# A change to a kernel

A Trainium2 kernel in raw Bass. Each change is traced through the code before it is run; then its result is given, and at the end why.

## The inputs

From the reference program:

~~~python
D_MODEL = 1024
BATCH = 1
SEQ = 256
DEPTH = 2
SB_HEAD_DIM = 64
SB_HEADS = D_MODEL // 128
SB_WIDTH = SB_HEADS * SB_HEAD_DIM
SB_BLOCK = 128
SSM_GROUP = 16
SSM_WIDTH = D_MODEL // 4
SSM_GROUPS = SSM_WIDTH // SSM_GROUP
SSM_STATE = 64
SSM_DT_MIN = 1e-3
SSM_DT_MAX = 1e-1
SSM_MAX_RE = -1e-4
CONV_WIDTH = D_MODEL // 4
CONV_K = 3
N_BRANCH = 3
IN_SIZES = (SB_WIDTH, SB_WIDTH, SB_WIDTH, SSM_WIDTH, CONV_WIDTH, CONV_WIDTH, CONV_WIDTH, N_BRANCH * D_MODEL)
IN_COLS = sum(IN_SIZES)
IN_SPLITS = [sum(IN_SIZES[:i + 1]) for i in range(len(IN_SIZES) - 1)]
FF_DIM = 7 * D_MODEL // 2
N_EXPERTS = 8
TOP_K = 2
N_DENSE = (DEPTH + 1) // 2
N_MOE = DEPTH // 2
EPS = 1e-6
kernel_name = 'hybrid_sb_s5_shortconv_moe_trunk'
~~~

The reference program's inputs, by name, type and shape:

~~~text
x: float32 [1, 256, 1024]
norm_mix: float32 [2, 1024]
w_in: float32 [2, 1024, 5632]
ssm_lambda_re: float32 [2, 16, 64]
ssm_lambda_im: float32 [2, 16, 64]
ssm_log_dt: float32 [2, 16]
ssm_b_re: float32 [2, 16, 64, 16]
ssm_b_im: float32 [2, 16, 64, 16]
ssm_c_re: float32 [2, 16, 16, 64]
ssm_c_im: float32 [2, 16, 16, 64]
ssm_d: float32 [2, 256]
ssm_w_glu: float32 [2, 256, 256]
conv_w: float32 [2, 3, 256]
w_br_a: float32 [2, 512, 1024]
w_br_b: float32 [2, 256, 1024]
w_br_c: float32 [2, 256, 1024]
w_out: float32 [2, 1024, 1024]
norm_ffn: float32 [2, 1024]
dense_w_gate: float32 [1, 1024, 3584]
dense_w_up: float32 [1, 1024, 3584]
dense_w_down: float32 [1, 3584, 1024]
moe_w_router: float32 [1, 1024, 8]
moe_w_gate: float32 [1, 8, 1024, 3584]
moe_w_up: float32 [1, 8, 1024, 3584]
moe_w_down: float32 [1, 8, 3584, 1024]
final_norm: float32 [1024]
~~~

## The kernel

This version passes the check below. Parts that the changes do not touch are left out, as marked.

~~~python
import math
import concourse.bass as bass
from concourse import mybir
from contextlib import ExitStack
def trunk_kernel(nc, x, gain_mix, w_in, lam_re, lam_im, log_dt, b_re, b_im, c_re, c_im, ssm_d, w_glu,
                 conv_w, w_br_a, w_br_b, w_br_c, w_out, gain_ffn, dense_gate, dense_up, dense_down,
                 w_router, moe_gate, moe_up, moe_down, gain_final, out):
    F32 = mybir.dt.float32
    F32R = mybir.dt.float32r
    I32 = mybir.dt.int32
    BF16 = mybir.dt.bfloat16
    ALU = mybir.AluOpType
    ACT = mybir.ActivationFunctionType
    AX = mybir.AxisListType
    P = 128
    L = x.shape[0]
    D = x.shape[1]
    DEPTH = w_in.shape[0]
    KT = D // P
    TT = L // P
# ... lines 21 to 34 left out
    NE = w_router.shape[2]
    SLOTS = 96
    ROUNDS = -(-L // SLOTS)
    CAND = ROUNDS * NE
# ... lines 39 to 45 left out
    GU = D // UC
# ... lines 47 to 50 left out
    for c in range(NHC):
        DENSE += [f"G{c}", f"U{c}"] + ([f"D{c - 1}"] if c else [])
    DENSE += [f"D{NHC - 1}"]
    GRP = 32
    NG = SLOTS // GRP
    NSET = 2
    HW = FF // NSET
    CHUNK = HW // 4
    FTILES = HW // P
    HALF_UNITS = 8
# ... lines 61 to 66 stand in the diff
    BLOCKS = item_blocks(0)[:-1]
    for i in range(1, UNROLLED):
        gu, d = item_blocks(i)[:4], item_blocks(i)[4:]
        BLOCKS += gu[:2] + [("d", 1, i - 1)] + gu[2:] + d[:1]
    BLOCKS += [("d", 1, UNROLLED - 1)] + item_blocks(UNROLLED)
    LOOP_AT = len(BLOCKS) - 6
    assert LOOP_AT % 2 == 0
    def units_in(kind):
        return HALF_UNITS if kind == "gu" else D_UNITS
    def uses_in(kind):
        return HALF_UNITS // 2 if kind == "gu" else D_UNITS
    def span_of(kind, u):
        size = HW if kind == "gu" else UW
        return u * size, u * size + size
    FULL_AT, USED_AT, full, used = [], [], [[0] * HALF_UNITS for h in range(2)], 0
    for n, b in enumerate(BLOCKS):
# ... lines 83 to 86 left out
        USED_AT.append(used)
        used += uses_in(b[0])
    BLOCK_AT = {b: n for n, b in enumerate(BLOCKS)}
    FULL_STEP = [FULL_AT[LOOP_AT + 4 + h][u] - FULL_AT[LOOP_AT - 2 + h][u] if u < D_UNITS else 2
                 for h in range(2) for u in range(HALF_UNITS)]
    assert USED_AT[LOOP_AT] == UNROLLED * USED
    def used_through(n, u):
        return USED_AT[n] + (u // 2 if BLOCKS[n][0] == "gu" else u) + 1
    def freed_at(n, u):
        lo, hi = span_of(BLOCKS[n][0], u)
        kind = BLOCKS[n - 2][0]
        return max(used_through(n - 2, v) for v in range(units_in(kind))
                   if span_of(kind, v)[0] < hi and lo < span_of(kind, v)[1])
    OUT_COLS = D // 2
# ... lines 101 to 106 stand in the diff
    SPLIT = [u for u in STREAM if not u[1].startswith("br")]
    assert STREAM[-RING:] == SPLIT[-RING:] and CW == UC
    S0 = len(SPLIT)
    AHEAD = 3
    GATE_OF = {"A": 0, "B": 1, "C": 2}
    def mixer_source(l, name):
        n = int(name[-1])
        if name[:-1] in ("q", "k", "v"):
            return cols(w_in[l], QW * "qkv".index(name[0]) + UC * n)
        if name[:-1] in ("u", "h", "b", "c"):
            return cols(w_in[l], 3 * QW + CW * "uhbc".index(name[0]))
        if name[0] == "g":
            return cols(w_in[l], GATE0 + GATE_OF[name[1]] * D + UC * n)
# ... lines 120 to 163 left out
    assert NE % 2 == 0
    INDEX = {g: n for n, g in enumerate(GROUPS)}
# ... lines 166 to 170 left out
    XQ = D // 4
# ... lines 172 to 174 left out
    with ctx:
        def sb(name, shape, dt=F32):
            return ctx.enter_context(nc.sbuf_tensor(name, shape, dt))
        def sem(name):
            return ctx.enter_context(nc.semaphore(name))
# ... lines 180 to 198 left out
        slot_no = sb("slot_no", [P, SLOTS])
# ... lines 200 to 213 left out
        def carve(n):
            at[0] += n
            assert at[0] <= ARENA, at[0]
            return arena[:, at[0] - n:at[0]]
# ... lines 218 to 234 left out
        MERGED_AT = at[0]
        merged = carve(KT * L).rearrange("p (t n) -> p t n", n=L)
        xnT = merged
        x_in = arena[:, 0:TT * D].rearrange("p (t n) -> p t n", n=D)
# ... lines 239 to 243 left out
        EW = NG * CHUNK
        esilu = carve(EW).rearrange("p (g n) -> p g n", g=NG)
        erow = carve(EW)
        xe = carve(KT * 2 * SLOTS).rearrange("p (k n) -> p k n", n=2 * SLOTS)
        eh = carve(NSET * EW).rearrange("p (b f n) -> p b f n", b=NSET, n=SLOTS)
        XC4 = D // 4
        x_rows = carve(NG * XC4)
        h_tok = carve(TT * D).rearrange("p (t n) -> p t n", n=D)
        xn_tok = carve(TT * D).rearrange("p (t n) -> p t n", n=D)
        y_out = arena[:, MERGED_AT:MERGED_AT + D]
        y_odd = arena[:, MERGED_AT + D:MERGED_AT + D + OUT_COLS]
        pick = carve(TT * SLOTS).rearrange("p (t n) -> p t n", n=SLOTS)
        g_row = carve(D)
        rank = carve(TT * NE).rearrange("p (t n) -> p t n", n=NE)
        later = carve(TT * NE).rearrange("p (t n) -> p t n", n=NE)
        block_no = carve(NE)
        dest = carve(2 * TT).rearrange("p (c t) -> p c t", t=TT)
        ends = carve(2 * TT).rearrange("p (c t) -> p c t", t=TT)
# ... lines 262 to 267 left out
        best = carve(2 * TT).rearrange("p (c t) -> p c t", t=TT)
        scores = carve(L)
        token_rstd = carve(TT)
        order = carve(TT * NE).rearrange("p (t n) -> p t n", n=NE)
        stat = carve(TT * 8).rearrange("p (t n) -> p t n", n=8)
        XC = CAND - NE
        active = carve(XC)
        place = carve(XC)
        value = carve(XC)
# ... lines 277 to 282 stand in the diff
        quarter_at = carve(2 * TT * 4).rearrange("p (c t q) -> p c t q", t=TT, q=4)
        sumsq = carve(2 * TT).rearrange("p (t c) -> p t c", c=2)
        first_half = carve(TT)
        from_last = carve(2 * TT).rearrange("p (c t) -> p c t", t=TT)
        in_last = carve(2 * TT).rearrange("p (c t) -> p c t", t=TT)
        last_share = carve(TT)
        last_base = carve(1)
        sel = carve(TT * P)
        assert at[0] <= MERGED_AT
# ... lines 292 to 302 left out
        items = sb("items", [P, CAND + 3], I32)
# ... lines 304 to 306 left out
        y_late = hT[:, :, :].rearrange("p k n -> p (k n)").rearrange("p (t n) -> p t n", n=D)
        acc = ctx.enter_context(nc.psum_tensor("acc", [P, 4, 512], F32))
        ssm_y = ctx.enter_context(nc.psum_tensor("ssm_y", [P, CT, L], F32))
        work = ctx.enter_context(nc.psum_tensor("work", [P, WB, 512], F32))
        attn_z = acc[:, :, 0:AW]
        gate_banks = [acc[:, 2, :], acc[:, 3, :], ssm_y[:, :, :].rearrange("p t n -> p (t n)")]
        up_banks = [work[:, g, :] for g in range(NG)]
        picked_banks = [acc[:, 2, :], acc[:, 3, :], work[:, 1, :], work[:, 2, :]]
# ... lines 315 to 378 left out
        unit_used = sem("unit_used")
        silu_set = sem("silu_set")
        erow_ready = sem("erow_ready")
        eh_ready = sem("eh_ready")
# ... lines 383 to 391 left out
        y_left = sem("y_left")
        y_moved = sem("y_moved")
# ... lines 394 to 399 left out
        y_high = sem("y_high")
        y_low = sem("y_low")
        y_stored = sem("y_stored")
# ... lines 403 to 411 left out
        items_ready = sem("items_ready")
# ... lines 413 to 494 left out
        def _(sp):
# ... lines 496 to 499 left out
            for n, (l, name) in enumerate(STREAM):
                if n == 1:
                    sp.wait_ge(params_loaded, 16 * PARAMS)
                if name in ("gC0", "gB0"):
                    if name == "gB0":
                        sp.wait_ge(work_done, Group((l, "gC", KT - 1)).done)
                    elif l:
                        sp.wait_ge(work_done, Group((l - 1, "gB", KT - 1)).done)
                    w = w_br_c[l] if name == "gC0" else w_br_b[l]
                    sp.dma_start(unit_view(br_slot[:, :], "br"), rows(w)).then_inc(br_full, 16)
                if n >= RING:
                    old_l, old = STREAM[n - RING]
                    if old[:2] == "br":
                        sp.wait_ge(work_done, Group((old_l, "g" + old[2], KT - 1)).done)
                    else:
                        sp.wait_ge(lo_ready, SPLIT.index((old_l, old)) + 1)
                if name[0] in "GUD":
                    c = int(name[1:])
                    src = {"G": dense_gate, "U": dense_up, "D": dense_down}[name[0]][0]
                    src = rows(src[UC * c:UC * c + UC, :]) if name[0] == "D" else cols(src, UC * c)
                else:
                    src = mixer_source(l, name)
                sp.dma_start(unit_view(ring[:, n % RING, :], name), src).then_inc(slot_full[n % RING], 16)
            def load_unit(n, u, e, first_item=False):
                kind, which = BLOCKS[n][:2]
                src = moe_down if kind == "d" else (moe_gate, moe_up)[u % 2]
                w = (src[0, e:e + 1, :, :] if isinstance(e, int) else src[0, bass.ds(e, 1), :, :])
                w = w.rearrange("a k n -> (a k) n")
                if kind == "d":
                    w = w[HW * which:HW * which + HW, :].rearrange("(p f) n -> p f n", f=FTILES)[:, 2 * u:2 * u + 2, :]
                else:
                    k = BLOCKS[n][3] * (KT // 2) + u // 2
                    cols_of = slice(HW * which, HW * which + HW)
# ... lines 533 to 536 left out
                sp.dma_start(moe_view(n, u), w).then_inc(moe_full[n % 2 * HALF_UNITS + u], 16)
            def load_rows(i, c):
                if not isinstance(i, int) or i > 1:
                    sp.wait_ge(xe_ready, i - 1)
                else:
                    sp.wait_ge(routed_stored, 16 * 2 * TT * 4)
                blocks = routed_quarters.rearrange("(c p g) n -> c p (g n)", p=P, g=NG)
                block = (blocks[c:c + 1, :, :] if isinstance(c, int) else blocks[bass.ds(c, 1), :, :])
                sp.dma_start(x_rows, block.rearrange("a p n -> (a p) n")).then_inc(x_rows_loaded, 16)
            def store_rows(i, c):
                sp.wait_ge(y_high, i + 1)
                sp.wait_ge(y_low, i + 1)
                block = (routed[c * SLOTS:c * SLOTS + SLOTS, :] if isinstance(c, int) else
                         routed.rearrange("(c s) d -> c s d", s=SLOTS)[bass.ds(c, 1), :, :]
                         .rearrange("a s d -> (a s) d"))
                sp.dma_start(block, y_out[0:SLOTS, :]).then_inc(y_stored, 16)
            def load_block(n, e, waited=0, shift=0):
                for u in range(units_in(BLOCKS[n][0])):
                    if freed_at(n, u) > waited:
                        waited = freed_at(n, u)
                        sp.wait_ge(unit_used, shift + waited)
                    load_unit(n, u, e, BLOCKS[n][2] == 0)
                return waited
            for u in range(HALF_UNITS):
                lo, hi = span_of("gu", u)
                behind = max(m for m in range(RING)
                             if (len(STREAM) + m) % RING in range(lo // UW, (hi - 1) // UW + 1))
                sp.wait_ge(lo_ready, S0 + behind - RING + 1)
                load_unit(0, u, 0, True)
            sp.wait_ge(work_done, Group((DEPTH - 1, "gB", KT - 1)).done)
            sp.wait_ge(work_done, Group((DEPTH - 1, "wo", KT - 1)).done)
# ... lines 568 to 589 stand in the diff
                    c = sp.value_load(items[0:1, bass.ds(i, 1)], min_val=0, max_val=CAND - 1)
                    new = sp.value_load(items[0:1, bass.ds(i + 1, 1)], min_val=0, max_val=CAND - 1)
                    for n in range(LOOP_AT, LOOP_AT + 6):
                        load_block(n, c % NE, 0, (i - UNROLLED) * USED)
                        if n == LOOP_AT + 2:
                            load_rows(i + 1, new)
                        if n == LOOP_AT + 3:
                            store_rows(i - 1, old)
            for n in range(2 * TT):
                t, lo = n // 2, n % 2 * OUT_COLS
                sp.wait_ge(rows_ready, n + 1)
                sp.dma_start(out[t * P:t * P + P, lo:lo + OUT_COLS], out_tile[:, t, lo:lo + OUT_COLS])\
                    .then_inc(out_stored, 16)
            sp.wait_ge(out_stored, 16 * 2 * TT)
        @block.tensor
        def _(pe):
# ... lines 606 to 623 left out
            def accumulate(out_ap, pairs, start=True, stop=True, shared=False):
                for n, (a, b) in enumerate(pairs):
                    last = nc.tensor.matmul(out_ap, a, b, start=start and n == 0,
                                            stop=stop and n == len(pairs) - 1, skip_group_check=shared)
                return last
            def idle_products(n):
                for i in range(n):
                    nc.tensor.matmul(ssm_y[:, 0, 0:P], neg_ones[:, :], ident[:, :], start=True, stop=True,
                                     skip_group_check=True)
# ... lines 633 to 882 left out
            def turn_residual(t):
                for q in range(4):
                    last = nc.tensor.transpose(acc[:, t, q * P:q * P + P],
# ... lines 886 to 911 left out
            def gather_half(half):
                bank = begin(Group(("gather0", half)))
                for q in range(HALF):
                    d = (half * HALF + q) * P
                    last = accumulate(bank[:, q * SLOTS:q * SLOTS + SLOTS],
                                      [(xn_tok[:, t, d:d + P], pick[:, t, 0:SLOTS]) for t in range(TT)])
# ... lines 918 to 922 left out
            def unit(n, u, i):
                sem_no = n % 2 * HALF_UNITS + u
                if isinstance(i, int):
                    pe.wait_ge(moe_full[sem_no], 16 * FULL_AT[n][u])
                else:
                    pe.wait_ge(moe_full[sem_no], i * (16 * FULL_STEP[sem_no])
                               + 16 * (FULL_AT[n][u] - UNROLLED * FULL_STEP[sem_no]))
                return moe_view(n, u)
            def block_of(kind, which, i, part):
                key = (kind, which, i if isinstance(i, int) else UNROLLED)
                return BLOCK_AT[key + (part,) if kind == "gu" else key]
            def gate_up(which, i, first_slot):
                for k in range(KT):
                    n = block_of("gu", which, i, k // (KT // 2))
                    u = k % (KT // 2) * 2
                    for kind, banks in enumerate((gate_banks, up_banks)):
# ... lines 939 to 949 stand in the diff
                                last = nc.tensor.matmul(banks[g][GRP * q:GRP * q + GRP, 0:CHUNK], x,
                                                        w[:, q * CHUNK:q * CHUNK + CHUNK],
                                                        start=k == 0, stop=k == KT - 1, skip_group_check=True)
                    last.then_inc(unit_used, 1)
            def down(which, i):
                pe.wait_ge(eh_ready, i * NSET + (which + 1))
# ... lines 956 to 973 stand in the diff
            gate_up(0, 0, 0)
            for t in (0, 1):
                turn_residual(t)
            gate_up(1, 0, 0)
            pe.wait_ge(h_tok_ready, 2 * TT)
            down(0, 0)
            for i in range(1, UNROLLED):
                pe.wait_ge(xe_ready, i)
                gate_up(0, i, i % 2 * SLOTS)
                down(1, i - 1)
                gate_up(1, i, i % 2 * SLOTS)
                down(0, i)
            down(1, UNROLLED - 1)
            pe.wait_ge(share_ready, 1)
            for t in range(TT):
                last = nc.tensor.transpose(work[0:SLOTS, 0, t * P:t * P + P], pick[:, t, :], ident[:, :])
            last.then_inc(sel_turned, 1)
            pe.wait_ge(items_ready, 1)
            n_items = pe.value_load(items[0:1, CAND + 1:CAND + 2], min_val=NE, max_val=CAND)
            with pe.Fori(UNROLLED, n_items) as i:
                pe.wait_ge(xe_ready, i)
                for which in range(NSET):
                    gate_up(which, i, UNROLLED % 2 * SLOTS)
                for which in range(NSET):
                    down(which, i)
            for half in range(2):
                if half == 0:
                    pe.wait_ge(y_left, n_items)
                else:
                    pe.wait_ge(y_high, n_items)
                    pe.wait_ge(y_low, n_items)
                for t in range(TT):
                    nc.tensor.matmul(picked_banks[half * TT + t], sel[0:SLOTS, t * P:t * P + P],
                                     y_out[0:SLOTS, half * OUT_COLS:half * OUT_COLS + OUT_COLS],
                                     start=True, stop=True).then_inc(picked, 1)
        @block.scalar
        def _(act):
            chain = [0]
            def link(ins):
                chain[0] += 1
                ins.then_inc(act_chain, 1)
                act.wait_ge(act_chain, chain[0])
# ... lines 1016 to 1020 left out
            for par in range(2):
                src = log_dt[par:par + 1].rearrange("q l j -> q (l j)").to_broadcast([P // 2, DEPTH * SJ])
# ... lines 1023 to 1029 left out
            def split(s):
# ... lines 1031 to 1034 left out
                nc.scalar.activation(parts[:, s % PARTS, 0, :], ring[:, n % RING, :], ACT.Copy)\
                    .then_inc(hi_ready, 1)
            splits = Splitter(split)
            def x_high(src, source, value):
                for k in range(KT):
                    act.wait_ge(source, value(k))
                    nc.scalar.activation(x_parts[0][:, k, :], src[:, k, :], ACT.Copy).then_inc(xs_hi_ready, 1)
            def square(l, part, k):
# ... lines 1043 to 1047 left out
            def dense_x_high(k):
# ... lines 1049 to 1053 left out
                nc.scalar.activation(x_parts[0][:, k, :], xnT[:, k, :], ACT.Copy).then_inc(xs_hi_ready, 1)
# ... lines 1055 to 1077 left out
            for l in range(DEPTH):
# ... lines 1079 to 1083 left out
                for kind, t in STEPS:
# ... lines 1085 to 1088 left out
                    if kind == "q":
                        bank = arrived(Group((l, kind, t)))
                        nc.scalar.activation(qT[:, 2 * t:2 * t + 2, :].rearrange("p t n -> p (t n)"), bank[:, :],
                                             ACT.Copy, scale=SCALE).then_inc(q_ready, 1)
# ... lines 1093 to 1130 left out
                    elif kind == "wo":
                        if t == 0:
                            act.preload_act_table_set("natural_log_exp_and_others")
                        elif l == 0 and t == KT - 1:
                            for k in range(KT):
                                dense_x_high(k)
                            square(l, 1, KT - 2)
                        else:
                            square(l, 1, t - 1)
                square(l, 1, KT - 1)
                if l:
                    root_mean_square(l, 1)
                else:
                    act.wait_ge(zeros_ready, 1)
                    act.dma_start(routed.rearrange("(n p) d -> p n d", p=P),
                                  zeros.unsqueeze(1).to_broadcast([P, CAND * SLOTS // P, D]))\
                        .then_inc(routed_cleared, 16)
                    def hidden_high(n):
# ... lines 1149 to 1152 left out
                        nc.scalar.activation(h_parts[:, c % 2, 0, f, :], hid[:, n % 2, :], ACT.Copy)\
                            .then_inc(hid_hi_ready, 1)
                    for c in range(NHC):
# ... lines 1156 to 1169 left out
                        if c:
                            splits.upto(0, f"D{c - 1}")
                    hidden_high(DENSE_TILES - 1)
                    act.preload_act_table_set("natural_log_exp_and_others")
                    splits.upto(0, f"D{NHC - 1}")
            act.dma_start(g_row, gain_final[0:1, :].to_broadcast([P, D])).then_inc(row_loaded, 16)
            act.wait_ge(rstd_ready, 2 * DEPTH)
            for t in range(2 * TT):
                bank = arrived(Group(("tok", t)))
                nc.scalar.activation(xn_tok[:, t // 2, (t % 2) * 512:(t % 2) * 512 + 512], bank[:, :], ACT.Copy,
# ... lines 1180 to 1184 left out
            def keep_residual(n, t):
                act.wait_ge(h_turned, n + 1)
                nc.scalar.activation(h_tok[:, t // 2, (t % 2) * 512:(t % 2) * 512 + 512], acc[:, t, :], ACT.Copy)\
# ... lines 1188 to 1190 left out
            def move_half(g):
                bank = arrived(g)
                nc.scalar.activation(xe[:, 0:HALF, 0:SLOTS],
                                     bank[:, 0:HALF * SLOTS].rearrange("p (t n) -> p t n", n=SLOTS),
                                     ACT.Copy).then_inc(xe_act, 1)
            move_half(Group(("gather0", 0)))
            def silu_gates(which, i):
                n = BLOCK_AT["gu", which, i if isinstance(i, int) else UNROLLED, 1]
                done = USED_AT[n] + uses_in("gu")
                if isinstance(i, int):
                    act.wait_ge(unit_used, done)
# ... lines 1202 to 1209 stand in the diff
                done = USED_AT[n] + uses_in("d")
                if isinstance(i, int):
                    act.wait_ge(unit_used, done)
                else:
                    act.wait_ge(unit_used, i * USED + (done - UNROLLED * USED))
# ... lines 1215 to 1220 stand in the diff
            act.preload_act_table(ACT.Silu)
            for i in range(UNROLLED):
                silu_gates(0, i)
                if i == 0:
                    for n, t in ((2, 0), (3, 1)):
                        keep_residual(n, t)
                else:
                    rows_high(i - 1)
                silu_gates(1, i)
            rows_high(UNROLLED - 1)
            act.wait_ge(items_ready, 1)
            n_items = act.value_load(items[0:1, CAND + 1:CAND + 2], min_val=NE, max_val=CAND)
            with act.Fori(UNROLLED, n_items) as i:
                for which in range(NSET):
                    silu_gates(which, i)
                rows_high(i)
            act.preload_act_table_set("natural_log_exp_and_others")
            for half in range(2):
                lo = half * OUT_COLS
                for t in range(TT):
                    act.wait_ge(h_summed, half * TT + t + 1)
                    nc.scalar.activation(xn_tok[:, t, lo:lo + OUT_COLS], h_tok[:, t, lo:lo + OUT_COLS], ACT.Square,
                                         accum_out=sumsq[:, t, half:half + 1]).then_inc(square_halves, 1)
                    act.wait_ge(square_halves, half * TT + t + 1)
                    if half == 0:
                        link(nc.scalar.activation(first_half[:, t:t + 1], sumsq[:, t, 0:1], ACT.Identity,
                                                  bias=bias[:, 0:1], scale=1.0 / D))
                    else:
                        link(nc.scalar.activation(sumsq[:, t, 1:2], sumsq[:, t, 1:2], ACT.Ln,
                                                  bias=first_half[:, t:t + 1], scale=1.0 / D))
# ... lines 1251 to 1253 left out
        def _(dve):
            chain = [0]
            def link(ins):
                chain[0] += 1
                ins.then_inc(dve_chain, 1)
                dve.wait_ge(dve_chain, chain[0])
# ... lines 1260 to 1262 left out
            tt, ts, stt = nc.vector.tensor_tensor, nc.vector.tensor_scalar, nc.vector.scalar_tensor_tensor
# ... lines 1264 to 1267 left out
            def split(s):
                n = STREAM.index(SPLIT[s])
                dve.wait_ge(hi_ready, s + 1)
                tt(parts[:, s % PARTS, 1, :], ring[:, n % RING, :], parts[:, s % PARTS, 0, :].bitcast(F32),
                   ALU.subtract).then_inc(lo_ready, 1)
            splits = Splitter(split)
            def x_rest(event, src, k):
                dve.wait_ge(xs_hi_ready, event * KT + k + 1)
                tt(x_parts[1][:, k, :], src[:, k, :], x_parts[0][:, k, :].bitcast(F32), ALU.subtract)\
# ... lines 1277 to 1305 left out
            ts(upright, upright, -1.0, math.pi / 2, ALU.mult, ALU.add).then_inc(angle_ready, 1)
# ... lines 1307 to 1368 left out
            for l in range(DEPTH):
                if l:
                    normalise(l, 0)
                for kind, t in STEPS:
# ... lines 1373 to 1396 left out
                    elif kind == "softplus":
                        dve.wait_ge(log_ready, 2 * l + t + 1)
                        stt(attn[:, :, :], attn_z, 0.0, attn[:, :, :], ALU.max, ALU.add).then_inc(stay_ready, 1)
                    elif kind == "attend":
                        dve.wait_ge(attn_done, 2 * l + t + 1)
                        nc.vector.tensor_copy(qT[:, 2 * t:2 * t + 2, :], acc[:, 0:2, 0:L]).then_inc(attn_read, 1)
# ... lines 1403 to 1486 left out
                if l == 0:
                    def hidden_rest(n):
                        c, f = n // FT, n % FT
                        dve.wait_ge(hid_hi_ready, n + 1)
                        tt(h_parts[:, c % 2, 1, f, :], hid[:, n % 2, :], h_parts[:, c % 2, 0, f, :].bitcast(F32),
                           ALU.subtract).then_inc(hid_split, 1)
                    for c in range(NHC):
# ... lines 1494 to 1497 left out
                        for n in range(c * FT, c * FT + FT):
# ... lines 1499 to 1503 left out
                            tt(scaled_pair[:, n % 2, :, :], bank[:, :].rearrange("p (q n) -> p q n", n=L),
                               rstd[:, :].unsqueeze(1).to_broadcast([P, 2, L]), ALU.mult).then_inc(pair_scaled, 1)
# ... lines 1506 to 1511 left out
                        if c:
                            splits.upto(0, f"D{c - 1}")
                    hidden_rest(DENSE_TILES - 1)
                    splits.upto(0, f"D{NHC - 1}")
                    for b in range(4):
                        dve.wait_ge(down_banks, b + 1)
                        tt(hT[:, 2 * b:2 * b + 2, :].rearrange("p t n -> p (t n)"),
                           hT[:, 2 * b:2 * b + 2, :].rearrange("p t n -> p (t n)"), acc[:, b, :], ALU.add)\
                            .then_inc(h_ready, 1)
            link(ts(low_first, slot_no[:, 0:NE], -1.0, float(NE), ALU.mult, ALU.add))
# ... lines 1522 to 1531 left out
            link(tt(hits[:, :, :, :], logits.unsqueeze(1).to_broadcast(both),
                    stat[:, :, 0:2].rearrange("p t c -> p c t").unsqueeze(3).to_broadcast(both), ALU.is_equal))
            link(tt(hits[:, :, :, :], hits[:, :, :, :], low_first.unsqueeze(1).unsqueeze(1).to_broadcast(both),
                    ALU.mult))
            link(nc.vector.reduce_max(best[:, 0, :], hits[:, 0, :, :], AX.X))
            link(tt(mask1[:, :, :], hits[:, 0, :, :], best[:, 0, :].unsqueeze(2).to_broadcast([P, TT, NE]),
                    ALU.is_equal))
            link(stt(hits[:, 1, :, :], mask1[:, :, :], 0.0, hits[:, 1, :, :], ALU.is_equal, ALU.mult))
            link(nc.vector.reduce_max(best[:, 1, :], hits[:, 1, :, :], AX.X))
            link(tt(mask2[:, :, :], hits[:, 1, :, :], best[:, 1, :].unsqueeze(2).to_broadcast([P, TT, NE]),
                    ALU.is_equal))
            tt(chosen[:, :, :], mask1[:, :, :], mask2[:, :, :], ALU.add).then_inc(chosen_ready, 1)
            tt(stat[:, :, 2:3], stat[:, :, 1:2], stat[:, :, 0:1], ALU.subtract).then_inc(diff_ready, 1)
            bank = arrived(Group(("rank", 0)))
            dve.wait_ge(chosen_ready, 1)
            stt(order[:, :, :], bank[:, 0:TT * NE].rearrange("p (t n) -> p t n", n=NE), 1.0, chosen[:, :, :],
                ALU.add, ALU.mult)
            nc.vector.tensor_copy(total, bank[:, TT * NE:TT * NE + NE]).then_inc(rank_read, 1)
            dve.wait_ge(rank_read, 1)
            for t in range(TT):
# ... lines 1552 to 1561 stand in the diff
                link(tt(later[:, :, :], rank[:, :, :], chosen_by[:, :, :], ALU.mult))
                link(nc.vector.reduce_sum(dest[:, n, :], later[:, :, :], AX.X))
# ... lines 1564 to 1578 stand in the diff
            nc.vector.tensor_copy(items[:, :], listf).then_inc(items_ready, 1)
            def move_half(g):
                bank = arrived(g)
                nc.vector.tensor_copy(xe[:, HALF:KT, 0:SLOTS],
                                      bank[:, 0:HALF * SLOTS].rearrange("p (t n) -> p t n", n=SLOTS))\
                    .then_inc(xe_dve, 1)
            move_half(Group(("gather0", 1)))
            for floors, size in ((block_of_place, SLOTS), (group_of_place, GRP)):
                link(ts(floors[:, :, :], ends[:, :, :], -(size - 1) / 2.0, 1.0 / size, ALU.add, ALU.mult))
                link(ts(floors[:, :, :], floors[:, :, :], magic, None, ALU.add))
                link(ts(floors[:, :, :], floors[:, :, :], -magic, None, ALU.add))
            link(ts(quarter_at[:, :, :, 0], ends[:, :, :], float(NG), None, ALU.mult))
            link(stt(quarter_at[:, :, :, 0], group_of_place[:, :, :], float(1 - NG * GRP), quarter_at[:, :, :, 0],
                     ALU.mult, ALU.add))
            link(stt(quarter_at[:, :, :, 0], block_of_place[:, :, :], float(4 * SLOTS - NG), quarter_at[:, :, :, 0],
                     ALU.mult, ALU.add))
            for q in range(1, 4):
                last = ts(quarter_at[:, :, :, q], quarter_at[:, :, :, 0], float(q * SLOTS), None, ALU.add)
# ... lines 1597 to 1599 left out
            link(ts(stat[:, :, 4:5], stat[:, :, 3:4], 1.0, None, ALU.add))
            link(nc.vector.reciprocal(stat[:, :, 5:6], stat[:, :, 4:5]))
            link(tt(stat[:, :, 6:7], stat[:, :, 3:4], stat[:, :, 5:6], ALU.mult))
            first, second = dest[:, 0, :], dest[:, 1, :]
            link(tt(share[:, 2, :], first, second, ALU.is_lt))
            link(ts(share[:, 3, :], share[:, 2, :], -1.0, 1.0, ALU.mult, ALU.add))
            top, other = stat[:, :, 5], stat[:, :, 6]
            link(tt(share[:, 0, :], top, share[:, 2, :], ALU.mult))
            link(tt(share[:, 1, :], top, share[:, 3, :], ALU.mult))
            link(tt(first, other, share[:, 3, :], ALU.mult))
# ... lines 1610 to 1618 stand in the diff
            for t in range(TT):
                link(ts(pick[:, t, :], slot_no[:, :], from_last[:, 0, t:t + 1], None, ALU.is_equal))
                last = stt(pick[:, t, :], slot_no[:, :], from_last[:, 1, t:t + 1], pick[:, t, :],
                           ALU.is_equal, ALU.add)
            last.then_inc(share_ready, 1)
# ... lines 1624 to 1642 stand in the diff
                    .then_inc(y_low, 1)
            for i in range(UNROLLED):
                hidden(0, i)
                if i:
                    rows_low(i - 1)
                turn_rows(i + 1, (i + 1) % 2 * SLOTS)
                hidden(1, i)
            dve.wait_ge(sel_turned, 1)
            nc.vector.tensor_copy(sel[0:SLOTS, :], work[0:SLOTS, 0, 0:TT * P]).then_inc(sel_ready, 1)
            rows_low(UNROLLED - 1)
            dve.wait_ge(items_ready, 1)
            n_items = dve.value_load(items[0:1, CAND + 1:CAND + 2], min_val=NE, max_val=CAND)
            with dve.Fori(UNROLLED, n_items) as i:
                for which in range(NSET):
                    hidden(which, i)
                turn_rows(i + 1, UNROLLED % 2 * SLOTS)
                rows_low(i)
            dve.wait_ge(rest_added, 2 * TT)
            for n in range(2 * TT):
                t, lo = n % TT, n // TT * OUT_COLS
                dve.wait_ge(picked, n + 1)
                stt(h_tok[:, t, lo:lo + OUT_COLS], picked_banks[n], last_share[:, t:t + 1],
                    h_tok[:, t, lo:lo + OUT_COLS], ALU.mult, ALU.add).then_inc(h_summed, 1)
            dve.wait_ge(row_loaded, 16)
            for n in range(2 * TT):
                t, lo = n // 2, n % 2 * OUT_COLS
                dve.wait_ge(final_rstd, t + 1)
                stt(out_tile[:, t, lo:lo + OUT_COLS], h_tok[:, t, lo:lo + OUT_COLS], sumsq[:, t, 1:2],
                    g_row[:, lo:lo + OUT_COLS], ALU.mult, ALU.mult).then_inc(rows_ready, 1)
        @block.gpsimd
        def _(pool):
            chain = [0]
            def link(ins):
                chain[0] += 1
                ins.then_inc(pool_chain, 1)
                pool.wait_ge(pool_chain, chain[0])
            tt, ts = nc.gpsimd.tensor_tensor, nc.gpsimd.tensor_scalar
# ... lines 1680 to 1683 left out
            nc.gpsimd.affine_select(out=neg_incl[:, :], in_=neg_incl[:, :], compare_op=ALU.is_ge, fill=0.0,
                                    base=0, pattern=[[-1, P]], channel_multiplier=1).then_inc(consts_made, 1)
            link(nc.gpsimd.memset(before_me[:, :], 1.0))
            link(nc.gpsimd.affine_select(out=before_me[:, :], in_=before_me[:, :], compare_op=ALU.is_gt, fill=0.0,
# ... lines 1688 to 1693 left out
            numbers = vtmp[:, 0, 0:SLOTS].bitcast(I32)
            link(nc.gpsimd.iota(numbers, pattern=[[1, SLOTS]], base=0, channel_multiplier=0))
            nc.gpsimd.tensor_copy(slot_no[:, :], numbers).then_inc(consts_made, 1)
            def mask(ready, number, masked):
                pool.wait_ge(ready, number)
                for lo in (0, L):
                    blk = attn[:, :, lo:lo + P]
                    last = nc.gpsimd.affine_select(out=blk, in_=blk, compare_op=ALU.is_gt, fill=0.0,
# ... lines 1702 to 1804 left out
            pool.wait_ge(items_ready, 1)
# ... lines 1806 to 1808 left out
            pool.wait_ge(y_stored, last_item * 16)
# ... lines 1810 to 1858 left out
~~~

## The check

Each version is built for the chip and then run in the instruction-level simulator with its race detector on. The run must end, and the outputs must be finite and agree with the reference within bounds. A version can fail by a data race, a semaphore race, a deadlock, NaN or inf, wrong values, a read of memory that it has not written, or a refusal by the build. The simulator fills memory that was never written with NaN and refuses most reads of bytes that still belong to an earlier tile. The race detector takes semaphore waits and drains, with what follows from them, as order. Queue order serves between TensorE's matmuls and transposes, except in the row-tile case below; on another engine it does not order a compute instruction's write after an earlier compute instruction's read, whatever the distance. It also counts as data races, when nothing orders them, two engines on one PSUM bank and 32-partition quadrant, reads included; two matmuls from different row tiles of one tiling mode into one bank and quadrant; and two Pool instructions in which different Q7 cores both read or both write the same 16 partitions, the cores being counted from each operand's start partition. A wait on an engine's compute instruction covers its earlier compute instructions. Most reads of SBUF or PSUM bytes last written under another tensor's name are refused, padding included.

## Change 1, to the kernel above

~~~diff
--- before.py
+++ after.py
@@ -61,6 +61,25 @@
     D_UNITS = FTILES // 2
     USED = NSET * (KT + D_UNITS)
     UNROLLED = NE - 1
+    FEW = SLOTS - GRP
+    FEW_AT = (1, 3, 6)
+    FEW_COLS = 3 * D // 4
+    SORTED_AT = [0] * NE
+    for r, at_item in enumerate(FEW_AT):
+        SORTED_AT[at_item] = r + 1
+    for r, at_item in enumerate([i for i in range(1, NE) if i not in FEW_AT]):
+        SORTED_AT[at_item] = len(FEW_AT) + r + 1
+    assert max(FEW_AT) < UNROLLED
+    def groups_of(i):
+        return NG - 1 if isinstance(i, int) and i in FEW_AT else NG
+    def groups_before(i, which, g):
+        if isinstance(i, int):
+            return sum(NSET * groups_of(j) for j in range(i)) + which * groups_of(i) + g
+        return i * (NG * NSET) + (which * NG + g - NSET * len(FEW_AT))
+    def full_items(i):
+        if isinstance(i, int):
+            return sum(groups_of(j) == NG for j in range(i))
+        return i - len(FEW_AT)
     assert KT == HALF_UNITS and HALF_UNITS * HW == D_UNITS * UW and NG == 3
     def item_blocks(i):
         return [("gu", 0, i, 0), ("gu", 0, i, 1), ("gu", 1, i, 0), ("gu", 1, i, 1), ("d", 0, i), ("d", 1, i)]
@@ -101,6 +120,7 @@
     OUT_ROUNDS = [[(0, 0, 0, 0, 0), (0, 0, 1, 0, 1), (0, 0, 2, 0, 2), (0, 1, 2, 0, 3)],
                   [(0, 1, 0, 1, 0), (0, 1, 1, 1, 1), (1, 1, 0, 1, 2), (1, 1, 1, 1, 3)],
                   [(1, 0, 0, 0, 0), (1, 0, 1, 0, 1), (1, 0, 2, 0, 2), (1, 1, 2, 0, 3)]]
+    FEW_ROUNDS = [[(kk, 0, 0, 0, 0), (kk, 0, 1, 0, 1), (kk, 1, 0, 0, 2), (kk, 1, 1, 0, 3)] for kk in range(2)]
     RING = 7
     PARTS = 3
     STREAM = [(0, n) for n in MIXER + DENSE] + [(1, n) for n in MIXER]
@@ -277,6 +297,14 @@
         grid = carve(XC * XC).rearrange("p (i c) -> p i c", c=XC)
         counts = carve(NE)
         listf = carve(CAND + 3)
+        crowd = carve(NE)
+        beats = carve(NE * NE).rearrange("p (i c) -> p i c", c=NE)
+        nth = carve(NE)
+        few = carve(NE)
+        cap = carve(NE)
+        step_up = carve(NE)
+        in_order = carve(NE)
+        over = carve(TT * NE).rearrange("p (t n) -> p t n", n=NE)
         total = carve(NE)
         block_of_place = carve(2 * TT).rearrange("p (c t) -> p c t", t=TT)
         group_of_place = carve(2 * TT).rearrange("p (c t) -> p c t", t=TT)
@@ -568,22 +596,27 @@
             for u in range(HALF_UNITS):
                 load_unit(1, u, 0, True)
             waited = 0
+            expert = [0] * (NE + 1)
             for n in range(2, LOOP_AT):
                 kind, which, i = BLOCKS[n][:3]
-                waited = load_block(n, i, waited)
+                if BLOCKS[n] == ("d", 0, 0):
+                    sp.wait_ge(items_ready, 1)
+                    expert[1] = sp.value_load(items[0:1, 1:2], min_val=0, max_val=NE - 1)
+                if BLOCKS[n] == ("gu", 1, i, 0) and i:
+                    expert[i + 1] = sp.value_load(items[0:1, i + 1:i + 2], min_val=0, max_val=NE - 1)
+                waited = load_block(n, expert[i], waited)
                 if BLOCKS[n] == (("gu", 1, i, 0) if i else ("d", 0, i)):
-                    load_rows(i + 1, i + 1)
+                    load_rows(i + 1, expert[i + 1])
                 if BLOCKS[n] == ("d", 0, i) and i:
-                    store_rows(i - 1, i - 1)
-            sp.wait_ge(items_ready, 1)
+                    store_rows(i - 1, expert[i - 1])
             n_items = sp.value_load(items[0:1, CAND + 1:CAND + 2], min_val=NE, max_val=CAND)
             new = sp.value_load(items[0:1, NE:NE + 1], min_val=0, max_val=CAND - 1)
             for n in range(LOOP_AT, LOOP_AT + 6):
-                waited = load_block(n, UNROLLED, waited)
+                waited = load_block(n, expert[UNROLLED], waited)
                 if n == LOOP_AT + 2:
                     load_rows(NE, new)
                 if n == LOOP_AT + 3:
-                    store_rows(UNROLLED - 1, UNROLLED - 1)
+                    store_rows(UNROLLED - 1, expert[UNROLLED - 1])
             with sp.If(n_items > NE):
                 with sp.Fori(NE, n_items) as i:
                     old = sp.value_load(items[0:1, bass.ds(i - 1, 1)], min_val=0, max_val=CAND - 1)
@@ -939,11 +972,15 @@
                         w = unit(n, u + kind, i)
                         if k == 0 and kind == 1 and isinstance(i, int) and (i, which) == (0, 0):
                             pe.wait_ge(xe_dve, 1)
-                        for g in range(NG):
+                        for g in range(groups_of(i)):
                             if k == 0 and (not isinstance(i, int) or i or which):
                                 if not isinstance(i, int) and (which, kind, g) == (0, 1, 0):
                                     pe.wait_ge(sel_ready, 1)
-                                free = i * (NG * NSET) + (NG * (which - 1) + g + 1)
+                                if isinstance(i, int):
+                                    old_i, old_set = (i, which - 1) if which else (i - 1, NSET - 1)
+                                    free = groups_before(old_i, old_set, min(g, groups_of(old_i) - 1) + 1)
+                                else:
+                                    free = groups_before(i, which - 1, g + 1)
                                 pe.wait_ge((silu_set, erow_ready)[kind], free)
                             x = xe[:, k, first_slot + g * GRP:first_slot + g * GRP + GRP]
                             for q in range(4):
@@ -956,18 +993,19 @@
                 if which == 0 and (not isinstance(i, int) or i):
                     pe.wait_ge(y_high, i)
                     pe.wait_ge(y_low, i)
+                rounds = OUT_ROUNDS if groups_of(i) == NG else FEW_ROUNDS
                 n = block_of("d", which, i, 0)
                 for u in range(D_UNITS):
                     w = unit(n, u, i)
                     begins = which == 0 and u == 0
                     ends = which == NSET - 1 and u == D_UNITS - 1
-                    for r, quads in enumerate(OUT_ROUNDS):
+                    for r, quads in enumerate(rounds):
                         for kk, half, g, b, q in quads:
                             last = nc.tensor.matmul(
                                 acc[GRP * q:GRP * q + GRP, b, :],
                                 eh[:, which, 2 * u + kk, g * GRP:g * GRP + GRP],
                                 w[:, kk, half * OUT_COLS:half * OUT_COLS + OUT_COLS],
-                                start=begins and r < 2, stop=ends and r > 0, skip_group_check=True)
+                                start=begins and r < len(rounds) - 1, stop=ends and r > 0, skip_group_check=True)
                     last.then_inc(unit_used, 1)
             pe.wait_ge(h_tok_ready, 2)
             pe.wait_ge(xe_act, 1)
@@ -1202,8 +1240,8 @@
                 else:
                     act.wait_ge(unit_used, i * USED + (done - UNROLLED * USED))
                 if not isinstance(i, int) or i or which:
-                    act.wait_ge(erow_ready, i * (NG * NSET) + NG * which)
-                for g in range(NG):
+                    act.wait_ge(erow_ready, groups_before(i, which, 0))
+                for g in range(groups_of(i)):
                     nc.scalar.activation(esilu[:, g, :], gate_banks[g][:, 0:CHUNK], ACT.Silu).then_inc(silu_set, 1)
             def rows_high(i):
                 n = BLOCK_AT["d", 1, i if isinstance(i, int) else UNROLLED]
@@ -1215,6 +1253,11 @@
                 if not isinstance(i, int) or i:
                     act.wait_ge(y_stored, i * 16)
                     act.wait_ge(y_low, i)
+                if groups_of(i) < NG:
+                    nc.scalar.activation(y_out[0:FEW, 0:OUT_COLS], acc[0:FEW, 0, :], ACT.Copy).then_inc(y_left, 1)
+                    nc.scalar.activation(y_out[0:FEW, OUT_COLS:FEW_COLS], acc[FEW:P, 0, 0:FEW_COLS - OUT_COLS], ACT.Copy)\
+                        .then_inc(y_high, 1)
+                    return
                 nc.scalar.activation(y_out[0:SLOTS, 0:OUT_COLS], acc[0:SLOTS, 0, :], ACT.Copy).then_inc(y_left, 1)
                 nc.scalar.activation(y_odd[0:2 * GRP, :], acc[2 * GRP:P, 1, :], ACT.Copy).then_inc(y_moved, 1)
                 nc.scalar.activation(y_out[2 * GRP:SLOTS, OUT_COLS:D], acc[SLOTS:P, 0, :], ACT.Copy).then_inc(y_high, 1)
@@ -1552,10 +1595,30 @@
                 last = ts(pick[:, t, :], slot_no[:, :], 1.0, order[:, t, 0:1], ALU.add, ALU.is_equal)
             last.then_inc(pick_ready, 1)
             link(ts(rank[:, :, :], order[:, :, :], -1.0, None, ALU.add))
+            link(stt(crowd[:, :], total, float(NE), slot_no[:, 0:NE], ALU.mult, ALU.add))
+            link(ts(crowd[:, 0:1], slot_no[:, 0:1], -1.0, None, ALU.add))
+            square = [P, NE, NE]
+            link(tt(beats[:, :, :], crowd.unsqueeze(1).to_broadcast(square), crowd.unsqueeze(2).to_broadcast(square),
+                    ALU.is_lt))
+            link(nc.vector.reduce_sum(nth, beats[:, :, :], AX.X))
+            link(tt(beats[:, :, :], nth.unsqueeze(1).to_broadcast(square),
+                    slot_no[:, 0:NE].unsqueeze(2).to_broadcast(square), ALU.is_equal))
+            link(tt(beats[:, :, :], beats[:, :, :], slot_no[:, 0:NE].unsqueeze(1).to_broadcast(square), ALU.mult))
+            link(nc.vector.reduce_sum(in_order, beats[:, :, :], AX.X))
+            link(ts(few[:, :], nth, float(len(FEW_AT)), None, ALU.is_le))
+            link(ts(cap[:, :], few, float(FEW - SLOTS), float(SLOTS), ALU.mult, ALU.add))
+            link(ts(cap[:, 0:1], slot_no[:, 0:1], float(SLOTS), None, ALU.add))
+            link(ts(step_up[:, :], cap, -1.0, float(NE * SLOTS), ALU.mult, ALU.add))
             link(ts(block_no[:, :], slot_no[:, 0:NE], float(SLOTS), None, ALU.mult))
+            each = [P, TT, NE]
+            link(tt(over[:, :, :], order[:, :, :], cap.unsqueeze(1).to_broadcast(each), ALU.subtract))
             for r in range(1, ROUNDS):
-                link(ts(later[:, :, :], order[:, :, :], float(SLOTS * r + 1), float(SLOTS * (NE - 1)),
-                        ALU.is_ge, ALU.mult))
+                if r == 1:
+                    link(ts(later[:, :, :], over[:, :, :], 1.0, None, ALU.is_ge))
+                    link(tt(later[:, :, :], later[:, :, :], step_up.unsqueeze(1).to_broadcast(each), ALU.mult))
+                else:
+                    link(ts(later[:, :, :], over[:, :, :], float(SLOTS * (r - 1) + 1), float(SLOTS * (NE - 1)),
+                            ALU.is_ge, ALU.mult))
                 link(tt(rank[:, :, :], rank[:, :, :], later[:, :, :], ALU.add))
             link(tt(rank[:, :, :], rank[:, :, :], block_no.unsqueeze(1).to_broadcast([P, TT, NE]), ALU.add))
             for n, chosen_by in enumerate((mask1, mask2)):
@@ -1564,15 +1627,18 @@
             link(tt(ends[:, 0, :], dest[:, 0, :], dest[:, 1, :], ALU.min))
             link(tt(ends[:, 1, :], dest[:, 0, :], dest[:, 1, :], ALU.max))
             nc.vector.tensor_copy(places[:, :, :], ends[:, :, :]).then_inc(places_ready, 1)
+            link(tt(crowd[:, :], total, cap, ALU.subtract))
             for r in range(1, ROUNDS):
-                link(ts(active[:, (r - 1) * NE:r * NE], total, float(SLOTS * r), None, ALU.is_gt))
+                link(ts(active[:, (r - 1) * NE:r * NE], crowd, float(SLOTS * (r - 1)), None, ALU.is_gt))
             link(nc.vector.tensor_tensor_scan(place, active, active, 0.0, ALU.add, ALU.max))
             link(tt(value, active, slot_no[:, NE:CAND], ALU.mult))
             link(tt(grid[:, :, :], place.unsqueeze(1).to_broadcast([P, XC, XC]),
                     slot_no[:, 1:XC + 1].unsqueeze(2).to_broadcast([P, XC, XC]), ALU.is_equal))
             link(tt(grid[:, :, :], grid[:, :, :], value.unsqueeze(1).to_broadcast([P, XC, XC]), ALU.mult))
             link(nc.vector.reduce_sum(listf[:, NE:CAND], grid[:, :, :], AX.X))
-            link(nc.vector.tensor_copy(listf[:, 0:NE], slot_no[:, 0:NE]))
+            for i in range(NE):
+                last = nc.vector.tensor_copy(listf[:, i:i + 1], in_order[:, SORTED_AT[i]:SORTED_AT[i] + 1])
+            link(last)
             link(ts(listf[:, CAND:CAND + 1], slot_no[:, 0:1], 0.0, None, ALU.mult))
             link(ts(listf[:, CAND + 1:CAND + 2], place[:, XC - 1:XC], float(NE), None, ALU.add))
             link(ts(listf[:, CAND + 2:CAND + 3], place[:, XC - 1:XC], float(NE - 1), None, ALU.add))
@@ -1610,9 +1676,11 @@
             link(tt(second, other, share[:, 2, :], ALU.mult))
             link(tt(share[:, 0:2, :], share[:, 0:2, :], dest[:, :, :], ALU.add))
             link(nc.vector.reduce_max(last_base, value, AX.X))
-            link(ts(last_base, last_base, float(NE - 1), float(-SLOTS), ALU.max, ALU.mult))
+            link(tt(last_base, last_base, listf[:, NE - 1:NE], ALU.max))
+            link(ts(last_base, last_base, float(-SLOTS), None, ALU.mult))
             link(ts(from_last[:, :, :], ends[:, :, :], last_base, None, ALU.add))
             link(ts(in_last[:, :, :], from_last[:, :, :], 0.0, None, ALU.is_ge))
+            link(stt(in_last[:, :, :], from_last[:, :, :], float(SLOTS), in_last[:, :, :], ALU.is_lt, ALU.mult))
             link(tt(in_last[:, :, :], in_last[:, :, :], share[:, 0:2, :], ALU.mult))
             link(tt(last_share, in_last[:, 0, :], in_last[:, 1, :], ALU.add))
             link(tt(share[:, 0:2, :], share[:, 0:2, :], in_last[:, :, :], ALU.subtract))
@@ -1624,19 +1692,27 @@
             def hidden(which, i):
                 if not isinstance(i, int) or i or which:
                     dve.wait_ge(eh_ready, i * NSET + which)
-                for g in range(NG):
-                    dve.wait_ge(silu_set, i * (NG * NSET) + (NG * which + g + 1))
+                ng = groups_of(i)
+                for g in range(ng):
+                    dve.wait_ge(silu_set, groups_before(i, which, g + 1))
                     tt(erow[:, g * CHUNK:(g + 1) * CHUNK], esilu[:, g, :], up_banks[g][:, 0:CHUNK], ALU.mult)\
                         .then_inc(erow_ready, 1)
-                dve.wait_ge(erow_ready, i * (NG * NSET) + NG * (which + 1))
-                nc.vector.transpose(eh[:, which, :, :].rearrange("p f (g n) -> p f g n", g=NG),
-                                    erow[:, :].rearrange("p (g i f) -> p f g i", g=NG, f=FTILES)).then_inc(eh_ready, 1)
+                dve.wait_ge(erow_ready, groups_before(i, which, ng))
+                nc.vector.transpose(eh[:, which, :, :].rearrange("p f (g n) -> p f g n", g=NG)[:, :, 0:ng, :],
+                                    erow[:, :].rearrange("p (g i f) -> p f g i", g=NG, f=FTILES)[:, :, 0:ng, :])\
+                    .then_inc(eh_ready, 1)
             def turn_rows(i, first_slot):
                 dve.wait_ge(x_rows_loaded, i * 16)
                 nc.vector.transpose(xe[:, :, first_slot:first_slot + SLOTS].rearrange("p f (g n) -> p f g n", g=NG),
                                     x_rows[:, :].rearrange("p (g i f) -> p f g i", g=NG, f=KT)).then_inc(xe_ready, 1)
             def rows_low(i):
-                dve.wait_ge(y_moved, i + 1)
+                if groups_of(i) < NG:
+                    dve.wait_ge(unit_used, USED_AT[BLOCK_AT["d", 1, i]] + uses_in("d"))
+                    dve.wait_ge(y_stored, i * 16)
+                    nc.vector.tensor_copy(y_out[0:FEW, FEW_COLS:D], acc[FEW:P, 0, FEW_COLS - OUT_COLS:OUT_COLS])\
+                        .then_inc(y_low, 1)
+                    return
+                dve.wait_ge(y_moved, full_items(i + 1))
                 if not isinstance(i, int) or i:
                     dve.wait_ge(y_stored, i * 16)
                 tt(y_out[0:2 * GRP, OUT_COLS:D], y_odd[0:2 * GRP, :], acc[0:2 * GRP, 1, :], ALU.add)\
~~~

### Trace

1. Hunks in diff order.
- Constants: `FEW` = 64, `FEW_AT` = (1, 3, 6), `FEW_COLS` = 768, `SORTED_AT`, and helpers `groups_of`, `groups_before`, `full_items`.
- `FEW_ROUNDS`: two rounds of four matmuls, all into `acc` bank 0, quadrants 0 to 3.
- New carves: `crowd`, `beats`, `nth`, `few`, `cap`, `step_up`, `in_order`, `over`.
- SP: expert numbers come from `items` by `value_load`; the `items_ready` wait moves to block ("d", 0, 0).
- PE `gate_up`: group count and the `silu_set`/`erow_ready` thresholds.
- PE `down`: choice of `rounds`, and the `start` condition.
- ACT `silu_gates`: group count and the `erow_ready` threshold.
- ACT `rows_high`: new branch with two copies out of `acc` bank 0; `y_left`, `y_high`, no `y_moved`.
- DVE routing: sort of experts by count, `cap`, `rank`, `active`, `listf`, `last_base`, `in_last`.
- DVE `hidden`: group count, sliced transpose. `rows_low`: new branch reading `acc` bank 0; `y_moved` threshold.

2. Constants. NE = 8, UNROLLED = 7, NG = 3, ROUNDS = 3, CAND = 24, OUT_COLS = 512. The first loop sets `SORTED_AT` at 1, 3, 6 to 1, 2, 3; the second sets it at 2, 4, 5, 7 to 4, 5, 6, 7. The result is [0, 1, 4, 2, 5, 6, 3, 7]. Items 1, 3, 6 have two groups. The carves add 8·6 + 64 + 16 = 128 floats a partition, too small to sum.

3. Group counters. Groups for items 0 to 6 are 3, 2, 3, 2, 3, 3, 2; their sum is 18, times NSET is 36. The dynamic form at i = 7, which = 0, g = 0 gives 42 − 6 = 36, which agrees. Can a PE wait ask for a value never reached? For `gate_up(0, 1)` the old set is (0, 1): `groups_before(0, 1, g+1)` = 4, 5, as before. For `gate_up(0, 2)` the old set is (1, 1): 6 + 2 + min(g, 1) + 1 = 9, 10, 10, and item 1 ends at 10. Bank 2 was last used by item 0, whose counts lie below 10, so it is free as well. For dynamic i = 7, which = 0: 42 − 3 + g + 1 − 6 = 34, 35, 36, while item 6 set 1 occupies counts 35 and 36. So g = 0 waits for 34 where group 0 of that set is released at 35. Does that leave the bank exposed? PE has by then run `down(1, 6)` behind `pe.wait_ge(eh_ready, i * NSET + (which + 1))` = 14. That transpose follows `dve.wait_ge(erow_ready, groups_before(i, which, ng))` = 36, which follows `silu_set` 36. The `eh_ready` wait therefore covers all of item 6's banks.

4. `y_moved`. ACT increments it only for full items. `rows_low(0)` waits `full_items(1)` = 1, `rows_low(2)` waits 2, `rows_low(5)` waits 4, and dynamic i = 7 waits 8 − 3 = 5. The full items through 7 are 0, 2, 4, 5, 7, which makes five. `y_left`, `y_high` and `y_low` still rise once per item, so `store_rows` and `down` keep their thresholds.

5. PSUM flags in `FEW_ROUNDS`. With two rounds, `start=begins and r < len(rounds) - 1` holds only for r = 0 of which = 0, u = 0. That is one start per quadrant of bank 0, and each quadrant holds a single group (half, g): q0 = (0, 0), q1 = (0, 1), q2 = (1, 0), q3 = (1, 1). The round kk = 1 accumulates. For `OUT_ROUNDS`, `len(rounds) - 1` = 2 reproduces the old condition. Slots 0 to 63 of half 0 lie in partitions 0:64 and those of half 1 in partitions 64:128, matching `acc[0:FEW, 0, :]` and `acc[FEW:P, 0, ...]`.

6. The two readers of bank 0 for a small item. ACT's second copy reads `acc[FEW:P, 0, 0:FEW_COLS - OUT_COLS]`: partitions 64 to 127, columns 0 to 255. DVE's copy reads `acc[FEW:P, 0, FEW_COLS - OUT_COLS:OUT_COLS]`: partitions 64 to 127, columns 256 to 511. Both are bank 0, quadrants 2 and 3. The Trainium skill, page "PSUM — Partial Sum Buffer", states that a ScalarE read with a VectorE read in one bank and quadrant collides even at disjoint columns. The check counts that pair as a data race.

7. Is the pair ordered? Take i = 1. ACT waits on `unit_used` for the end of block ("d", 1, 1), then `y_stored` ≥ 16 and `y_low` ≥ 1. That last value is met by `rows_low(0)`, not by the copy of item 1, which raises `y_low` to 2. DVE waits `dve.wait_ge(unit_used, USED_AT[BLOCK_AT["d", 1, i]] + uses_in("d"))` and `y_stored` ≥ 16, and on nothing from ACT's `rows_high`; the branch returns before the `y_moved` wait.

Indirect order through other semaphores: in trip i = 2, ACT runs `silu_gates(0, 2)`, `rows_high(1)`, `silu_gates(1, 2)`. DVE runs `hidden(0, 2)`, `rows_low(1)`, then `hidden(1, 2)`. DVE's latest ACT wait before its copy is `silu_set` ≥ 13, raised by `silu_gates(0, 2)`, which precedes `rows_high(1)`. ACT's latest DVE-derived knowledge is `erow_ready` ≥ 10, `y_low` ≥ 1, and `eh_ready` ≥ 4 by way of PE's `down(1, 1)`. All of these precede `rows_low(1)` on DVE. `y_stored` ≥ 16 is the store of item 0. Neither copy is ordered after the other, and both are released by the same `unit_used` value. The same pair recurs for items 3 and 6. In the full branch DVE reads `acc[0:2 * GRP, 1, :]`, bank 1 quadrants 0 and 1, which ACT never reads, so that conflict is new.

8. SP. Could the earlier `items_ready` wait hang? It comes before block ("d", 0, 0). DVE raises it in the routing code ahead of `move_half` and every `hidden`, so it needs no MoE weight block. The order for items 1 to 6 is gu(0,i,0), gu(0,i,1), d(1,i−1), gu(1,i,0). `expert[1]` is loaded before gu(0,1,0); `expert[i + 1]` is loaded at gu(1,i,0), before its use in `load_rows`. `expert[7]` is set at i = 6 for the block loop at `LOOP_AT`. Seven values are loaded into registers; the Trainium skill does not say how many SP has, so nothing is concluded from it.

9. Routing arithmetic. `crowd` = 8·total + e, with entry 0 set to −1, so the values are distinct and `nth` is a permutation with expert 0 at 0. `in_order[k]` is the expert with `nth` = k. `few` marks `nth` ≤ 3, and `cap[:, 0:1]` is reset to 96. An overflow token has rank = order − 1 + 768 − cap, which is slot order − cap − 1 of block e + 8; the next round adds 672. `active` uses total − cap > 96(r − 1), which is consistent with that. `last_base` takes the larger of the last overflow block and `listf[7]`, and the added `is_lt` clears `in_last` for places above that block. The rewrites of `crowd`, `cap` and `beats` each follow a `link`, and each new name is written before it is read.

10. Other accesses. For small items the transpose writes only groups 0 and 1 of `eh`, and `FEW_ROUNDS` reads only those. `store_rows` sends `y_out[0:SLOTS, :]`, whose rows 64 to 95 still hold item 0's or a later full item's finite values; no place points at them because the cap is 64. The three new writes to `y_out` cover columns 0:512, 512:768 and 768:1024, disjoint, each behind `y_stored`. The operands are PSUM reads starting at partition 64 on ACT and DVE, which both engines may read. The readers of `y_stored` on Pool are left out.

11. Weighing. The counters, flags and routing close on the printed lines. The unordered ACT and DVE reads of `acc` bank 0, quadrants 2 and 3, lack an ordering edge on every schedule and are first met at item 1. A refusal by the build over SP registers is possible but not shown by any printed line. The forecast is a failure by a PSUM bank conflict, reported as a data race.

Verdict before the run: it fails with a data race (chance of passing: 5 in 100).

### Result

The version failed with a data race.

~~~text
PsumBankConflict: PSUM bank conflict (core 0): Activation READ(acc) and the earlier DVE READ(acc) both use PSUM bank 0, partitions 64-95, and nothing orders them: the earlier instruction is DVE instruction #748 and engine Activation is only synchronized with DVE instructions through #743.
Prior Instruction I-14579 : DVE TensorCopy wait:S[y_stored]>=16 out=[dt.float32@arena_set+15108:[[16392, 64], [1, 256]]] in=[dt.float32@acc_set+131328:[[2048, 64], [1, 256]]]  update:S[y_low]++1
Current Instruction I-12862 : ACT Activation out=[dt.float32@arena_set+14852:[[16392, 64], [1, 256]]] in=[dt.float32@acc_set+131072:[[2048, 64], [1, 256]], 0, 1, 0] func=ActivationFunctionType.Copy  update:S[y_high]++1
~~~

## Trying a fix

Steps 6 and 7 found it: `acc` bank 0, partitions 64-95, with DVE #748 raising `y_low`, ACT's copy raising `y_high`, and ACT synchronized with DVE only through #743. The repair here orders the small-item pair; waiting for `y_high` on DVE mends items 1, 3 and 6.

~~~diff
--- before.py
+++ after.py
@@ -1708,5 +1708,5 @@
             def rows_low(i):
                 if groups_of(i) < NG:
-                    dve.wait_ge(unit_used, USED_AT[BLOCK_AT["d", 1, i]] + uses_in("d"))
+                    dve.wait_ge(y_high, i + 1)
                     dve.wait_ge(y_stored, i * 16)
                     nc.vector.tensor_copy(y_out[0:FEW, FEW_COLS:D], acc[FEW:P, 0, FEW_COLS - OUT_COLS:OUT_COLS])\
~~~

`y_high` rises once per item, so `i + 1` names the second ACT copy, itself behind the `unit_used` wait that covers the matmuls. No cycle arises: `rows_high(i)` needs only `y_low` of the item before, and `silu_gates(0, i + 1)` needs results that DVE gives before this wait. Later increments of `y_high` follow on ACT. The remaining risk is a fault in routing or in left-out lines that this conflict hid. Chance of passing: 87 in 100.

The patched version passed the check.

The run confirms that ordering the two reads of the small item clears the conflict and that nothing hidden behind it failed; the patched version was not run on a chip. It cures the fault, but DVE's copy no longer overlaps either ACT copy, including the one of partitions 0 to 63, which never conflicted. "`rows_high(i)` needs only `y_low` of the item before" is false: it also waits on `unit_used` and `y_stored`. No cycle follows.

## Why change 1 failed

Two engines must not use one PSUM bank and quadrant unordered, reads and disjoint columns included. The rule comes from the check and from the Trainium skill, page "PSUM — Partial Sum Buffer". Before the change, DVE's `acc[0:2 * GRP, 1, :]` shared no bank and quadrant with ACT's three copies in `rows_high`. On a chip, that page reports a collision error and wrong read data when such reads overlap (not run).

The trace in hindsight. Steps 6 and 7 decided it, with the right pair and item 1. Step 7 is false in "which ACT never reads": `keep_residual(3, 1)` reads `acc[:, 1, :]`, all four quadrants of bank 1; the printed `rows_high` does avoid quadrants 0 and 1 there. Step 10 is false in "`y_stored` on Pool are left out": `pool.wait_ge(y_stored, last_item * 16)` is printed. Step 8's claim that `items_ready` needs no weight block rested on left-out routing lines; the patched version keeps that wait and ends. The register doubt of steps 8 and 11 is settled: the failing and the patched version both built with the same seven loads.

To carry over. When a change repacks matmul outputs into PSUM or splits their evacuation between ScalarE and VectorE, list bank and quadrant for each engine's reads and writes. Two engines that split one bank and quadrant by columns need an order between their accesses, by a semaphore wait of their own or by a chain of waits that already exists.
